# A change to a kernel

A Trainium2 kernel in raw Bass. Each change is traced through the code before it is run; then its result is given, and at the end why.

## The inputs

From the reference program:

~~~python
D_MODEL = 1024
BATCH = 1
SEQ = 256
DEPTH = 2
HEAD_DIM = 64
NORM_EPS = 1e-6
NEG = -1e30
N_EVEN = (DEPTH + 1) // 2
N_ODD = DEPTH // 2
A_HEADS = 8
A_PATTERNS = ((128, 1), (512, 4), (2048, 16))
A_WIDTH = A_HEADS * HEAD_DIM
B_HEADS = 8
B_Q_LORA = D_MODEL // 4
B_KV_LORA = D_MODEL // 8
B_NOPE = HEAD_DIM
B_ROPE = HEAD_DIM // 2
B_V = HEAD_DIM
B_QBLOCK = 128
ROPE_THETA = 10000.0
B_WIDTH = B_HEADS * B_V
IN_E_WIDTH = 3 * A_WIDTH + B_Q_LORA + B_KV_LORA + B_ROPE
MIX_E_WIDTH = A_WIDTH + B_WIDTH
C_HEADS = D_MODEL // HEAD_DIM
C_WIDTH = C_HEADS * HEAD_DIM
GRID_W = 64
NA_ROWS = 8
NA_COLS = 16
NA_KEY_COLS = 2 * NA_COLS
D_FF = ((8 * D_MODEL // 3 + 255) // 256) * 256
N_EXPERTS = 8
TOP_K = 2
D_FF_EXPERT = 7 * D_MODEL // 2
kernel_name = "hybrid_dilated_mla_natten_moe_encoder"
_drawn_inputs = setup_inputs
def setup_inputs(seed: int = 0) -> dict:
    key = jax.random.key(seed)
    keys = iter(jax.random.split(key, 32))
    f32 = jnp.float32
    def normal(shape, fan_in):
        return jax.random.normal(next(keys), shape, f32) * (fan_in ** -0.5)
    def gain(shape):
        return 1.0 + 0.05 * jax.random.normal(next(keys), shape, f32)
    return {
        "x": jax.random.normal(next(keys), (BATCH, SEQ, D_MODEL), f32),
        "ln_mix_e": gain((N_EVEN, D_MODEL)),
        "w_in_e": normal((N_EVEN, D_MODEL, IN_E_WIDTH), D_MODEL),
        "mla_q_norm": gain((N_EVEN, B_Q_LORA)),
        "mla_w_uq": normal((N_EVEN, B_Q_LORA, B_HEADS * (B_NOPE + B_ROPE)), B_Q_LORA),
        "mla_kv_norm": gain((N_EVEN, B_KV_LORA)),
        "mla_w_ukv": normal((N_EVEN, B_KV_LORA, B_HEADS * (B_NOPE + B_V)), B_KV_LORA),
        "w_out_e": normal((N_EVEN, MIX_E_WIDTH, D_MODEL), MIX_E_WIDTH),
        "ln_ffn_e": gain((N_EVEN, D_MODEL)),
        "ffn_w_gate": normal((N_EVEN, D_MODEL, D_FF), D_MODEL),
        "ffn_w_up": normal((N_EVEN, D_MODEL, D_FF), D_MODEL),
        "ffn_w_down": normal((N_EVEN, D_FF, D_MODEL), D_FF),
        "ln_mix_o": gain((N_ODD, D_MODEL)),
        "na_w_qkv": normal((N_ODD, D_MODEL, 3 * C_WIDTH), D_MODEL),
        "na_rpb": 0.1 * jax.random.normal(next(keys), (N_ODD, C_HEADS, 2 * NA_ROWS - 1, 2 * NA_COLS - 1), f32),
        "na_w_out": normal((N_ODD, C_WIDTH, D_MODEL), C_WIDTH),
        "ln_ffn_o": gain((N_ODD, D_MODEL)),
        "moe_router": normal((N_ODD, D_MODEL, N_EXPERTS), D_MODEL),
        "moe_w_gate": normal((N_ODD, N_EXPERTS, D_MODEL, D_FF_EXPERT), D_MODEL),
        "moe_w_up": normal((N_ODD, N_EXPERTS, D_MODEL, D_FF_EXPERT), D_MODEL),
        "moe_w_down": normal((N_ODD, N_EXPERTS, D_FF_EXPERT, D_MODEL), D_FF_EXPERT),
        "ln_final": gain((D_MODEL,)),
    }
def setup_inputs(seed=0):
    import zlib
    import numpy as np
    out = dict(_drawn_inputs(seed))
    spreads = {}
    factors = {'mla_q_norm': 4.611,
     'mla_kv_norm': 3.174,
     'ln_mix_o': 4.27,
     'na_rpb': 3.966,
     'ln_ffn_o': 3.456}
    for name, (base, spread) in spreads.items():
        noise = np.random.default_rng([zlib.crc32(name.encode()), seed]).standard_normal(out[name].shape)
        drawn = base * np.exp(spread * noise) if base else spread * noise
        out[name] = __import__('jax').numpy.asarray(drawn.astype(out[name].dtype))
    for name, factor in factors.items():
        out[name] = (out[name] * factor).astype(out[name].dtype)
    return out
~~~

## The kernel

This version passes the check below. Parts that the changes do not touch are left out, as marked.

~~~python
from contextlib import ExitStack
import numpy as np
import concourse.bass as bass
from concourse import mybir
ALU = mybir.AluOpType
ACT = mybir.ActivationFunctionType
F32 = mybir.dt.float32
F32R = mybir.dt.float32r
BF16 = mybir.dt.bfloat16
I32 = mybir.dt.int32
U32 = mybir.dt.uint32
AX_X = mybir.AxisListType.X
P = 128
D = 1024
SEQ = 256
T = SEQ // P
KD = D // P
# ... lines 18 to 23 left out
QL, KVL, ROPE = 256, 128, 32
BK = HD + ROPE
# ... lines 26 to 37 left out
SMALL = 64
BIG_V, SMALL_V = (0, 2, 3, 5, 7), (1, 4, 6)
# ... lines 40 to 45 left out
        for v, after in zip(SMALL_V, SMALL_AFTER):
# ... lines 47 to 70 left out
SLOTS = 96
SWEEPS = -(-SEQ // SLOTS)
# ... lines 73 to 77 left out
U_MOE = U_OUT1 + 4
IN_COLS = [(3 * A_W, QL), (3 * A_W + QL, KVL + ROPE)] + [(256 * i, 256) for i in range(6)]
X_TILES = {1: 0, 2: 4, 3: 8, 4: 12}
# ... lines 81 to 83 left out
SCAT_BANK = (6, 7, 2, 3)
# ... lines 85 to 89 left out
C_ID, C_TRI, C_IOTA, C_ONES = 1152, 1280, 1408, 1696
# ... lines 91 to 124 left out
class Unit:
    def __init__(self, s, k=0, part=None, behind=PARTS):
        self.s, self.k, self.own, self.behind = s, k, part, behind
    def count(self, ahead=0):
        return self.k * RING + (self.s + 1 + ahead)
    def early(self, back):
        return isinstance(self.k, int) and self.s < back
    @property
    def raw(self):
        return self.s % RING
    @property
    def part(self):
        return self.s % PARTS if self.own is None else self.own
    def filled(self):
        return self.k * 16 + 16 * (self.s // RING + 1)
def trunk(nc, x, ln_mix_e, w_in_e, mla_q_norm, mla_w_uq, mla_kv_norm, mla_w_ukv, w_out_e,
          ln_ffn_e, ffn_w_gate, ffn_w_up, ffn_w_down, ln_mix_o, na_w_qkv, na_rpb, na_w_out,
          ln_ffn_o, moe_router, moe_w_gate, moe_w_up, moe_w_down, ln_final, gain_cols, tables, out):
    with ExitStack() as ctx:
        def sb(name, shape, dt=F32):
            return ctx.enter_context(nc.sbuf_tensor(name, shape, dt))
        def sem(name):
            return ctx.enter_context(nc.semaphore(name))
# ... lines 148 to 150 left out
        xres = sb("xres", [P, T, D])
        xn = sb("xn", [P, T, D])
# ... lines 153 to 157 left out
        gain_t = sb("gain_t", [P, 4, KD])
# ... lines 159 to 169 left out
        qk_hi = sb("qk_hi", [P, 4096], F32R)
        qk_lo = sb("qk_lo", [P, 4096], F32R)
        arena = sb("arena", [P, 8928])
        banks = ctx.enter_context(nc.psum_tensor("banks", [P, 8, HALF], F32))
        ident = tab[:, C_ID:C_ID + P]
        ones = tab[:, C_ONES:C_ONES + P]
        def part_of(offset, n):
            return arena[:, offset:offset + n]
# ... lines 178 to 181 left out
        qa_t = [padded(w, AH // 2) for w in (qk_hi, qk_lo)]
        ka_t = [heads_of(w, 2048, 1024, AH // 2) for w in (qk_hi, qk_lo)]
        qc_t = [padded(w, CH // 2) for w in (qk_hi, qk_lo)]
# ... lines 185 to 187 left out
        lat_t = [[heads_of(w, 3072, 1024, 2)[:, h, :] for h in range(2)]
                 + [v.rearrange("p k s -> p (k s)")[:, 512 * h:512 * h + 512] for h in range(4)]
                 + [hid_w[:, h, :] for h in range(2)]
                 for w, v, hid_w in ((qk_hi, t_hi, h_hi), (qk_lo, t_lo, h_lo))]
        va = part_of(0, 1024).rearrange("p (t c) -> p t c", t=T)
        ql = part_of(1024, 512).rearrange("p (t c) -> p t c", t=T)
        qn = part_of(1536, 512).rearrange("p (t c) -> p t c", t=T)
        kl = part_of(2048, 320).rearrange("p (t c) -> p t c", t=T)
        kvn = part_of(2368, 256).rearrange("p (t c) -> p t c", t=T)
        k_tmp_a = xn[:, 0, :].rearrange("p (i a s) -> p i a s", i=2, a=2)
        k_tmp_c = xn[:].rearrange("p t (i a s) -> p (t i) a s", i=2, a=2)
        diag = xn[:, 1, 0:2 * P].rearrange("p (t c) -> p t c", t=T)
        k_tmp = part_of(2624, 128).rearrange("p (n t c) -> p n t c", n=4, t=T)
        k_pe = part_of(2752, 64).rearrange("p (t c) -> p t c", t=T)
        kvn_t = part_of(2816, 256)
        ukv = part_of(3072, 1024)
        uq = part_of(4096, 1536).rearrange("p (k c) -> p k c", k=2)
        k_tok = part_of(5632, 1536).rearrange("p (t h c) -> p t h c", t=T, h=BH)
        vb = part_of(7168, 1024).rearrange("p (t h c) -> p t h c", t=T, h=BH)
        qn_t = part_of(1024, 512).rearrange("p (k s) -> p k s", k=2)
        q_tmp = part_of(1024, 1024).rearrange("p (n t h c) -> p n t h c", n=4, t=T, h=BH)
        q_tok = part_of(4096, 1536).rearrange("p (t h c) -> p t h c", t=T, h=BH)
        bias_a = [part_of(o, 512) for o in (8192, 3072, 3584, 1024, 1536, 2048, 2560)]
        prob = part_of(4096, 2048).rearrange("p (b s) -> p b s", b=4)
        prob_t = part_of(6144, 1024).rearrange("p (b s) -> p b s", b=2)
        turned = [prob_t[:, i, :] for i in range(2)]
        turned_c = turned + [xn[:, t, HALF:D] for t in range(T)]
# ... lines 215 to 221 left out
        vc = part_of(0, 2048).rearrange("p (t c) -> p t c", t=T)
        rpb = [part_of(o, 8 * RPB_RUN).rearrange("p (h f) -> p h f", h=8) for o in (2048, 7168)]
        gain_rows = [part_of(7424, D), part_of(3072, D)]
        act_g = part_of(0, 512)
# ... lines 226 to 232 stand in the diff
        t_big = [(t_hi[:, :, 0:P], t_lo[:, :, 0:P]),
# ... lines 234 to 240 stand in the diff
        logits = r[:, 0:16].rearrange("p (t e) -> p t e", t=T)
        top_v = r[:, 16:32].rearrange("p (t e) -> p t e", t=T)
        top_f = r[:, 32:48].rearrange("p (t e) -> p t e", t=T)
        one_ab = r[:, 48:80].rearrange("p (t c e) -> p t c e", t=T, c=2)
        gate = r[:, 80:96].rearrange("p (t e) -> p t e", t=T)
        mask = r[:, 96:112].rearrange("p (t e) -> p t e", t=T)
        place = r[:, 112:128].rearrange("p (t e) -> p t e", t=T)
# ... lines 248 to 253 left out
        rows_d =  nc.dram_tensor("x_rows", (SEQ, D), F32, kind="Internal").ap()
        x_tok = part_of(5120, 1024)
        pick_x = part_of(6144, T * SLOTS).rearrange("p (t s) -> p t s", t=T)
        row_i = sb("row_i", [P, 1], U32)
        sum_d = [nc.dram_tensor(f"moe_sum{i}", (SEQ + P, D), F32, kind="Internal").ap() for i in range(SWEEPS)]
        y_tok = part_of(6400, 1024)
# ... lines 260 to 265 left out
        sort = part_of(1024, 512)
# ... lines 267 to 295 left out
        tab_b = sem("tab_b")
        ident_in, w0_full, w0_hi, w0_lo = sem("ident_in"), sem("w0_full"), sem("w0_hi"), sem("w0_lo")
# ... lines 298 to 304 stand in the diff
        ss_done, ms_done = sem("ss_done"), sem("ms_done")
        std_done, rstd_done, xn_ready = sem("std_done"), sem("rstd_done"), sem("xn_ready")
        t_mm, t_hi_done, t_lo_done = sem("t_mm"), sem("t_hi_done"), sem("t_lo_done")
# ... lines 308 to 316 left out
        x_tile = sem("x_tile")
        silu_done, hid_done = sem("silu_done"), sem("hid_done")
# ... lines 319 to 325 stand in the diff
        pick_step, pick_ready, gath_mm = sem("pick_step"), sem("pick_ready"), sem("gath_mm")
        gath_hi, gath_lo = sem("gath_hi"), sem("gath_lo")
        pair_mm, pair_hi, pair_lo = sem("pair_mm"), sem("pair_hi"), sem("pair_lo")
        pickc_ready = sem("pickc_ready")
        comb_mm, comb_out = sem("comb_mm"), sem("comb_out")
# ... lines 331 to 337 stand in the diff
        slot_step, slot_set, y_free, add_done = sem("slot_step"), sem("slot_set"), sem("y_free"), sem("add_done")
        idx_mm, idx_ready, x_tok_in = sem("idx_mm"), sem("idx_ready"), sem("x_tok_in")
# ... lines 340 to 346 left out
        def moe_sweep(eng, first, middle, edge, last, sweep, ahead=None):
            base = U_MOE + sweep * E * MOE_UNITS
# ... lines 349 to 362 left out
        spare = [w[:, 0:UNIT] for w in (qk_hi, qk_lo)]
# ... lines 364 to 367 left out
        def moe_unit(i):
            turn = i % (PARTS + 1)
            return Unit(U_MOE + i, 0, (U_MOE + turn) % PARTS if turn < PARTS else PARTS,
                        PARTS if i < PARTS else PARTS + 1)
        def unit_of(base, e, c, j=0):
            if isinstance(e, int) and isinstance(j, int) and base == U_MOE:
# ... lines 374 to 377 left out
        def _(sp):
            def load(u, src):
# ... lines 380 to 382 left out
                dst = raw[:, u.raw, 0:k * n].rearrange("p (k n) -> p k n", k=k)
                sp.dma_start(dst, src).then_inc(raw_full[u.raw], 16)
# ... lines 385 to 388 left out
            for t in range(T):
                sp.dma_start(xres[:, t, :], x[0, t * P:(t + 1) * P, :]).then_inc(x_in[t], 16)
# ... lines 391 to 455 left out
            for t in range(T):
                sp.wait_ge(xn_ready, XN_ROWS[4] + t + 1)
                sp.dma_start(out[0, t * P:(t + 1) * P, :], xn[:, t, :]).then_inc(out_sent, 16)
            sp.wait_ge(out_sent, 16 * T)
        @block.scalar
        def _(act):
            act.dma_start(tab[:, C_ID:C_ID + P], tables[:, C_ID:C_ID + P]).then_inc(ident_in, 16)
            act.dma_start(gain_t[:], gain_cols.rearrange("p (n k) -> p n k", n=4)).then_inc(gain_in[0], 16)
            def hi(u, n=UNIT):
                act.wait_ge(raw_full[u.raw], u.filled())
                if not u.early(PARTS):
                    act.wait_ge(used, u.count(-u.behind))
                act.copy(tile_hi(u, n), raw[:, u.raw, 0:n]).then_inc(hi_done, 1)
            def warm(func):
                act.activation(warm_out.pop(), one, func)
            def norm_stats(n, after=None):
                warm(ACT.Sqrt)
                for t in range(T):
                    if n == 0:
                        act.wait_ge(x_in[t], 16)
                    else:
                        act.wait_ge(x_tile, X_TILES[n] + t + 1)
# ... lines 478 to 483 left out
            def turned_hi(q, n, bank):
                for i in range(4):
                    act.wait_ge(t_mm, 4 * q + i + 1)
# ... lines 487 to 489 left out
                    last.then_inc(t_hi_done, 1)
# ... lines 491 to 496 left out
            def split_group_hi(q, g, bank):
                for i in range(2):
                    c = 4 * g + 2 * i
                    act.wait_ge(t_mm, 4 * q + 2 * g + i + 1)
                    act.copy(t_hi[:, c:c + 2, :],
                             banks[:, bank[i], :].rearrange("p (k s) -> p k s", k=2)).then_inc(t_hi_done, 1)
            def split_t_hi(q):
                for i in range(4):
                    act.wait_ge(t_mm, 4 * q + i + 1)
                    act.copy(t_hi[:, 2 * i:2 * i + 2, :],
                             banks[:, i, :].rearrange("p (k s) -> p k s", k=2)).then_inc(t_hi_done, 1)
# ... lines 508 to 514 left out
            for i in range(4):
                act.wait_ge(t_mm, i + 1)
                for k in (2 * i, 2 * i + 1):
                    last = act.activation(t_hi[:, k, :], banks[:, i, (k % 2) * SEQ:(k % 2 + 1) * SEQ], ACT.Copy,
                                          scale=gain_t[:, 0, k:k + 1])
                last.then_inc(t_hi_done, 1)
# ... lines 521 to 534 left out
            def in_out(i):
# ... lines 536 to 542 left out
                else:
                    act.wait_ge(rstd_done, 2)
                    for t in range(T):
                        rows_t = src[:, t, :] if i else banks[:, 4 + 3 * t, 0:QL]
# ... lines 547 to 596 left out
            def softmax(n, kind, h):
                b = n % 4
                act.wait_ge(max_ready, n + 1)
                for t in range(T):
                    src = (banks[:, S_BANK[b]] if kind == "latent" else prob_of(n)[:, b])[:, t * SEQ:(t + 1) * SEQ]
                    last = act.activation(prob_of(n)[:, b, t * SEQ:(t + 1) * SEQ], src, ACT.Exp,
                                          bias=neg_max[:, b, t:t + 1],
                                          scale=BK ** -0.5 if kind == "latent" else 1.0,
# ... lines 605 to 661 left out
            def qkv_out(i):
# ... lines 663 to 668 left out
                elif i < 8:
                    act.wait_ge(k_scaled, 2 + i - 3)
                    last = act.copy(kc_t[0][i - 4], k_tmp_c[:, i - 4])
                else:
                    act.wait_ge(rstd_done, 6)
                    for t in range(T):
                        last = act.activation(vc[:, t, 256 * (i - 8):256 * (i - 8) + 256], src[:, t, :], ACT.Copy,
                                              scale=rstd[:, t:t + 1])
# ... lines 677 to 702 left out
                    split_group_hi(4, 0, (0, 1))
            split_group_hi(4, 1, (3, 6))
            for i in range(3):
                hi(Unit(U_OUT1 + 3 + i))
# ... lines 707 to 725 stand in the diff
                    act.copy(t_hi[:, 4 * i:4 * i + 4, 0:SLOTS],
                             banks[:, 2 + i, 0:4 * SLOTS].rearrange("p (k s) -> p k s", k=4)).then_inc(gath_hi, 1)
            def first_hi(v):
                for i, b in enumerate(PAIR_BANK):
                    act.wait_ge(pair_mm, v // E * 4 + i + 1)
                    for k in range(2):
# ... lines 732 to 735 left out
                        else:
                            last = act.activation(t_hi[:, kk, 0:SLOTS], banks[:, b, cols], ACT.Copy,
                                                  scale=gain_t[:, 3, kk:kk + 1])
                    last.then_inc(pair_hi, 1)
            def silu(u, bank=4, scale=rs_s):
                act.wait_ge(used, u.count())
                act.activation(act_g[0:SLOTS], banks[0:SLOTS, bank, :], ACT.Silu, scale=scale[0:SLOTS]).then_inc(silu_done, 1)
# ... lines 743 to 748 left out
            def y_scaled(u, v, sweep):
# ... lines 750 to 752 left out
                for c in range(2):
                    act.activation(y_tok[0:SLOTS, c * HALF:(c + 1) * HALF], banks[0:SLOTS, c, :], ACT.Copy,
                                   scale=gate_s[0:SLOTS]).then_inc(y_free, 1)
# ... lines 756 to 821 left out
            def silu_small(n):
                act.wait_ge(shift_mm, 2 * small_steps(n) + 1)
                v = ORDER[n][0]
                act.activation(act_g[0:SMALL], banks[0:SMALL, 4, :], ACT.Silu,
                               scale=slot_rs[0:SMALL, v:v + 1]).then_inc(silu_done, 1)
# ... lines 827 to 840 left out
            def rows_hi(n):
# ... lines 842 to 847 left out
                else:
                    act.wait_ge(gath_mm, count + 1)
                    dst = t_big[BIG_V.index(v) % 2][0]
                    act.copy(dst[:, 4 * half:4 * half + 4, 0:SLOTS],
                             banks[:, 7, 0:4 * SLOTS].rearrange("p (k s) -> p k s", k=4)).then_inc(gath_hi, 1)
            def y_sent(n):
# ... lines 854 to 862 left out
                for c in range(2):
                    act.activation(y_tok[0:rows_v, c * HALF:(c + 1) * HALF], banks[0:rows_v, bank + c, :], ACT.Copy,
                                   scale=slot_gate[0:rows_v, v:v + 1]).then_inc(y_free, 1)
            def last_hi():
# ... lines 867 to 869 left out
                hi(moe_unit(6 * (STEPS - 1) + 5))
                comb_copy(0)
# ... lines 872 to 879 stand in the diff
            hi(moe_unit(6))
            hi(moe_unit(7))
# ... lines 882 to 926 left out
            for t in range(T):
                act.wait_ge(x_tile, X_TILES[4] + t + 1)
                act.activation(xn[:, t, :], xres[:, t, :], ACT.Square, accum_out=sums_sq[:, t:t + 1]).then_inc(ss_done, 1)
# ... lines 930 to 932 left out
        def _(dve):
# ... lines 934 to 937 left out
            def lo(u, n=UNIT):
                dve.wait_ge(hi_done, u.count())
                dve.tensor_tensor(tile_lo(u, n), raw[:, u.raw, 0:n], tile_hi(u, n).bitcast(F32),
                                  ALU.subtract).then_inc(lo_done, 1)
# ... lines 942 to 953 left out
            def turned_lo(q, n, bank):
                for i in range(4):
                    dve.wait_ge(t_hi_done, 4 * q + i + 1)
# ... lines 957 to 962 left out
            def row_factors(n):
                dve.wait_ge(ss_done, 2 * n + 2)
                dve.tensor_scalar(mean_sq[:], sums_sq[:], 1.0 / D, EPS, ALU.mult, ALU.add).then_inc(ms_done, 2)
# ... lines 966 to 972 left out
            def split_group_lo(q, g, bank):
                for i in range(2):
                    c = 4 * g + 2 * i
                    dve.wait_ge(t_hi_done, 4 * q + 2 * g + i + 1)
                    dve.tensor_tensor(t_lo[:, c:c + 2, :], banks[:, bank[i], :].rearrange("p (k s) -> p k s", k=2),
                                      t_hi[:, c:c + 2, :].bitcast(F32), ALU.subtract).then_inc(t_lo_done, 1)
            def split_t_lo(q):
                for i in range(4):
                    dve.wait_ge(t_hi_done, 4 * q + i + 1)
                    dve.tensor_tensor(t_lo[:, 2 * i:2 * i + 2, :],
                                      banks[:, i, :].rearrange("p (k s) -> p k s", k=2),
                                      t_hi[:, 2 * i:2 * i + 2, :].bitcast(F32), ALU.subtract).then_inc(t_lo_done, 1)
            dve.wait_ge(gain_in[0], 16)
            for i in range(4):
                dve.wait_ge(t_hi_done, i + 1)
# ... lines 988 to 994 left out
                dve.tensor_tensor(w_lo[:, 0, cut], raw[:, 0, cut], w_hi[:, 0, cut].bitcast(F32),
                                  ALU.subtract).then_inc(w0_lo if i < 3 else lo_done, 1)
            dve.wait_ge(ss_done, 2)
            dve.tensor_scalar(mean_sq[:], sums_sq[:], 1.0 / D, EPS, ALU.mult, ALU.add).then_inc(ms_done, 2)
# ... lines 999 to 1008 left out
            def rest(dst, dst_hi, bank, n_out):
                dve.wait_ge(proj_out, n_out)
                dve.tensor_tensor(dst, banks[:, bank, :].rearrange("p (a b) -> p a b", a=2), dst_hi.bitcast(F32),
                                  ALU.subtract).then_inc(qk_rest, 1)
# ... lines 1013 to 1020 left out
            def in_rest(i):
                if i < 4:
                    rest_queries(qa_t, i - 2, 4 + i % 4, i + 1)
                else:
                    c = slice(2 * (i - 4), 2 * (i - 4) + 2)
                    dve.wait_ge(proj_out, i + 1)
                    dve.tensor_tensor(ka_t[1][:, c, :], k_tmp_a[:, i - 4], ka_t[0][:, c, :].bitcast(F32),
                                      ALU.subtract).then_inc(qk_rest, 1)
# ... lines 1029 to 1088 left out
            def lat_lo(h):
                dve.wait_ge(lat_a, 6 + h)
                dve.tensor_tensor(lat_t[1][h][0:BK, :], banks[0:BK, 7, :], lat_t[0][h][0:BK, :].bitcast(F32),
                                  ALU.subtract).then_inc(lat_v, 1)
# ... lines 1093 to 1154 left out
            def residual(bank, u):
                dve.wait_ge(used, u + 1)
                for t in range(T):
                    both = xres[:, t, :].rearrange("p (a b) -> p a b", a=2)
                    dve.tensor_tensor(both, both, banks[:, bank + 2 * t:bank + 2 * t + 2, :],
                                      ALU.add).then_inc(x_tile, 1)
            def residual_by_half(n, bank, u, factor=None):
                for c in range(2):
# ... lines 1163 to 1166 left out
                    for t in range(T):
                        cols = xres[:, t, c * HALF:(c + 1) * HALF]
                        out_half = banks[:, bank[2 * t + c], :]
                        if factor is None:
                            dve.tensor_tensor(cols, cols, out_half, ALU.add).then_inc(x_tile, 1)
                        else:
                            dve.scalar_tensor_tensor(out=cols, in0=out_half, scalar=factor[:, t:t + 1], in1=cols,
                                                     op0=ALU.mult, op1=ALU.add).then_inc(x_tile, 1)
# ... lines 1175 to 1180 left out
            def ffn_dve(u_g, u_u, j, jj):
# ... lines 1182 to 1189 left out
                dve.tensor_tensor(h_lo[:, jj, :], hid[:], h_hi[:, jj, :].bitcast(F32),
                                  ALU.subtract).then_inc(h_lo_done, 1)
# ... lines 1192 to 1205 left out
            def rest_keys(u):
                dve.wait_ge(proj_out, 12 + u + 1)
                dve.tensor_tensor(kc_t[1][u], k_tmp_c[:, u], kc_t[0][u].bitcast(F32), ALU.subtract).then_inc(qk_rest, 1)
# ... lines 1209 to 1231 left out
            head_group(3, 512)
            split_group_lo(4, 1, (3, 6))
# ... lines 1234 to 1248 stand in the diff
            dve.tensor_copy(logits_t, banks[0:E, 0, 0:SEQ]).then_inc(lt_out, 1)
            dve.wait_ge(route_mm, 1)
# ... lines 1251 to 1260 left out
            dve.tensor_tensor(top_w[:, :, 0], top_v[:, :, 1], top_v[:, :, 0], ALU.subtract).then_inc(route_step, 1)
# ... lines 1262 to 1268 left out
            dve.tensor_tensor(mask_m[:], one_ab[:, :, 0, :], one_ab[:, :, 1, :], ALU.add).then_inc(route_v, 1)
            dve.tensor_tensor(mask[:], one_ab[:, :, 0, :], one_ab[:, :, 1, :], ALU.add).then_inc(route_m, 1)
            dve.wait_ge(rstd_done, 8)
            dve.tensor_tensor(top_w[:, :, 0], top_w[:, :, 0], rstd[:], ALU.mult).then_inc(route_v, 1)
# ... lines 1273 to 1275 left out
            dve.scalar_tensor_tensor(out=place[:], in0=banks[:, 6, 0:16].rearrange("p (t e) -> p t e", t=T),
                                     scalar=1.0, in1=mask[:], op0=ALU.add, op1=ALU.mult).then_inc(route_step, 1)
            dve.wait_ge(route_step, 6)
            dve.tensor_scalar(place[:], place[:], -1.0, None, ALU.add).then_inc(route_v, 1)
            dve.wait_ge(route_v, 3)
            for t in range(T):
                last = dve.tensor_scalar(pick[:, t, :], tab[:, C_IOTA:C_IOTA + SLOTS], place[:, t, 0:1], None,
# ... lines 1283 to 1291 left out
            for t in range(T):
                last = dve.tensor_scalar(gate[:, t, :], one_ab[:, t, 0, :], top_w[:, t, 2:3], None, ALU.mult)
# ... lines 1294 to 1298 left out
            last.then_inc(route_v, 1)
            def gather_lo(v, sweep):
                for i in range(2):
                    dve.wait_ge(gath_hi, (v - sweep) * 2 + (i - 1))
                    dve.tensor_tensor(t_lo[:, 4 * i:4 * i + 4, 0:SLOTS],
                                      banks[:, 2 + i, 0:4 * SLOTS].rearrange("p (k s) -> p k s", k=4),
                                      t_hi[:, 4 * i:4 * i + 4, 0:SLOTS].bitcast(F32), ALU.subtract).then_inc(gath_lo, 1)
# ... lines 1306 to 1327 left out
            def hid_t_lo(s, slot=0):
                dve.wait_ge(h_hi_done, s + (FFN_STEPS + 1))
                dve.tensor_tensor(inner(h_lo, slot), turned_in(), inner(h_hi, slot).bitcast(F32),
                                  ALU.subtract).then_inc(h_lo_done, 1)
# ... lines 1332 to 1346 left out
            def y_split(v):
                for c in range(2):
                    cols = slice(c * HALF, (c + 1) * HALF)
                    dve.wait_ge(y_out, v * 2 + (c + 1))
                    dve.tensor_tensor(y_lo[0:SLOTS, cols], banks[0:SLOTS, c, :], y_hi[0:SLOTS, cols].bitcast(F32),
                                      ALU.subtract).then_inc(y_rest, 1)
            def add_y(v):
                dve.wait_ge(gate_ready, v + 1)
                for i, (t, c) in enumerate(((0, 0), (1, 0), (0, 1), (1, 1))):
                    dve.wait_ge(scat_mm, v * 4 + (i + 1))
                    cols = xres[:, t, c * HALF:(c + 1) * HALF]
# ... lines 1358 to 1369 left out
            def ahead(e, sweep):
                slot_turn(e + sweep * E, sweep)
# ... lines 1372 to 1382 stand in the diff
                slot_rows(sweep * E)
                slot_norm(sweep * E, sweep * E * MOE_STEPS)
# ... lines 1385 to 1438 left out
            def sort_experts():
# ... lines 1440 to 1465 left out
                dve.tensor_tensor(place_o, place[:], extra.unsqueeze(1).broadcast_to([P, T, E]), ALU.add)
# ... lines 1467 to 1469 left out
                dve.wait_ge(route_v, 4)
                dve.tensor_tensor(spread, each, gate[:].unsqueeze(2).broadcast_to([P, T, E, E]),
# ... lines 1472 to 1492 left out
            def hid_lo(n):
                dve.wait_ge(h_hi_done, n + (FFN_STEPS + 1))
                if ORDER[n][0] in SMALL_V:
                    dve.tensor_tensor(h_small[:, :, SMALL:2 * SMALL],
                                      banks[:, 6, 0:4 * SMALL].rearrange("p (k s) -> p k s", k=4),
                                      h_small[:, :, 0:SMALL].bitcast(F32), ALU.subtract).then_inc(h_lo_done, 1)
                else:
                    dve.tensor_tensor(inner(h_lo, 0), turned_in(), inner(h_hi, 0).bitcast(F32),
                                      ALU.subtract).then_inc(h_lo_done, 1)
            def rows_lo(n):
                v, half = TURN_AT[n]
                count = turned_count(n)
                if half is None:
                    dve.wait_ge(gath_hi, count + 2)
                    dve.tensor_tensor(t_small[:, :, SMALL:2 * SMALL],
                                      banks[:, 7, :].rearrange("p (k s) -> p k s", k=KD),
                                      t_small[:, :, 0:SMALL].bitcast(F32), ALU.subtract).then_inc(gath_lo, 2)
                else:
                    dve.wait_ge(gath_hi, count + 1)
                    ks = slice(4 * half, 4 * half + 4)
                    high, rest = t_big[BIG_V.index(v) % 2]
# ... lines 1514 to 1523 stand in the diff
            dve.wait_ge(idx_ready, 1)
            gated(0, 5, slot_rs[:, 0:1])
# ... lines 1526 to 1570 left out
            dve.engine_nop().then_inc(x_tile, 2)
            norm_apply(4, 0)
        @block.tensor
        def _(pe):
# ... lines 1575 to 1581 left out
            def transpose_xn(q, before):
                for t in range(T):
                    pe.wait_ge(xn_ready, before + t + 1)
                    for i in range(4):
# ... lines 1586 to 1589 left out
                        if t == T - 1:
                            last.then_inc(t_mm, 1)
            def turn_group(g, bank):
                for i in range(2):
# ... lines 1594 to 1598 left out
                    last.then_inc(t_mm, 1)
            def columns(u, bank, n, transposed, split=None):
                pe.wait_ge(lo_done, u.count())
                hi_w, lo_w = unit_parts(u, KD, n)
                for m in range(2):
                    cut = slice(m * P, (m + 1) * P)
                    dst = banks[:, bank, m * 256:m * 256 + (256 if transposed else n)]
# ... lines 1606 to 1637 left out
            def turn_x(n, bank):
                for c in range(2):
                    for t in range(T):
                        pe.wait_ge(x_tile, 4 * (n - 1) + 2 * c + t + 1)
                        for k in range(4):
# ... lines 1643 to 1645 left out
                            if t == T - 1 and k % 2 == 1:
                                last.then_inc(t_mm, 1)
# ... lines 1648 to 1656 left out
            for t in range(T):
                pe.wait_ge(x_in[t], 16)
                for i in range(4):
# ... lines 1660 to 1662 left out
                    if t == T - 1:
                        last.then_inc(t_mm, 1)
# ... lines 1665 to 1726 left out
            def scores(n, kind, h):
# ... lines 1728 to 1751 left out
                for t in range(T):
                    dst = banks[:, b, t * SEQ:(t + 1) * SEQ]
# ... lines 1754 to 1891 left out
            turn_group(1, (3, 6))
            out_proj(U_OUT1, 4, (1, 2, 3))
            turn_x(3, 3)
            pe.wait_ge(router_in, 16)
# ... lines 1896 to 1901 stand in the diff
            pe.wait_ge(lt_out, 1)
            for t in range(T):
# ... lines 1904 to 1906 left out
            pe.wait_ge(route_v, 1)
# ... lines 1908 to 1915 left out
            def gather(v, sweep):
                pe.wait_ge(pick_ready, sweep + 1)
# ... lines 1918 to 1926 stand in the diff
                pe.wait_ge(pickx_ready, v + 1)
                pe.wait_ge(rs_in, 1)
# ... lines 1929 to 1975 left out
            def scatter(v, s):
# ... lines 1977 to 1979 left out
                for i, (t, c) in enumerate(((0, 0), (1, 0), (0, 1), (1, 1))):
# ... lines 1981 to 1983 left out
                    dst, lhs = banks[:, SCAT_BANK[i], :], comb[0:SLOTS, t * P:(t + 1) * P]
                    pe.matmul(dst, lhs, y_hi[0:SLOTS, cols], start=True, stop=False)
                    pe.matmul(dst, lhs, y_lo[0:SLOTS, cols], start=False, stop=True).then_inc(scat_mm, 1)
# ... lines 1987 to 1991 left out
            def ahead(e, sweep):
                slots(e + sweep * E + 1)
# ... lines 1994 to 2000 stand in the diff
                moe_down(base, [(0, 8 + i, 0) for i in range(2)], s, start=True)
                turn_hid(s + 1)
# ... lines 2003 to 2045 left out
            def step_gate_up(n, bank=4, gathered=False, between=None):
                v = ORDER[n][0]
                for i in range(4):
# ... lines 2049 to 2055 left out
                    for k in range(4):
# ... lines 2057 to 2059 left out
                        dst = banks[:, bank + i // 2, :]
                        if v in SMALL_V:
                            pe.matmul(dst, t_small[:, kk, :], hi_w[:, k, :], start=kk == 0, stop=False)
                            last = pe.matmul(dst, t_small[:, kk, :], lo_w[:, k, :], start=False, stop=kk == KD - 1)
                        else:
                            high, rest = t_big[BIG_V.index(v) % 2]
                            last = three(dst, high[:, kk, :], rest[:, kk, :], hi_w[:, k, :], lo_w[:, k, :], kk == 0,
# ... lines 2067 to 2075 left out
            def step_down(n, which=(0, 1)):
                v, j = ORDER[n]
                first_unit = 6 * (n + 1) + 2
                if v in SMALL_V:
# ... lines 2080 to 2084 left out
                    for i in which:
                        u = moe_unit(first_unit + i)
                        pe.wait_ge(lo_done, u.count())
                        hi_w, lo_w = unit_parts(u, 2, D)
# ... lines 2089 to 2097 left out
                else:
# ... lines 2099 to 2101 left out
                    moe_down(U_MOE, [(0, first_unit + i, 0) for i in range(2)], n, start=j == 0,
                             stop=j == MOE_STEPS - 1, which=which)
            def step_turn(n):
                if ORDER[n][0] in SMALL_V:
                    pe.wait_ge(hid_done, n + (FFN_STEPS + 1))
                    for k in range(4):
                        last = pe.transpose(banks[:, 6, k * SMALL:(k + 1) * SMALL], hid[0:SMALL, k * P:(k + 1) * P],
                                            ident[0:SMALL, 0:SMALL])
# ... lines 2110 to 2116 stand in the diff
            step_down(0)
            step_turn(1)
# ... lines 2119 to 2139 left out
            last(E - 1, U_MOE, 0)
# ... lines 2141 to 2148 left out
        def _(pool):
# ... lines 2150 to 2156 left out
            for w in (qk_hi, qk_lo):
# ... lines 2158 to 2191 left out
            pool.dma_start(gain_rows[1], over_partitions(ln_ffn_o, D)).then_inc(gain_in[3], 16)
            pool.dma_start(gain_rows[0], over_partitions(ln_final, D)).then_inc(gain_in[4], 16)
            pool.memset(shift[:, P - SMALL:P].bitcast(F32), 0.0)
            pool.tensor_copy(shift[:, 0:SMALL], ident[:, P - SMALL:P]).then_inc(shift_set, 1)
            def pick_rows(e, v, places, tables_v):
                if v:
                    pool.wait_ge(pickx_ready, v)
                    pool.wait_ge(idx_mm, v)
                of_gate, of_place = tables_v
                pool.tensor_copy(token_in[:, :, 1:2], of_gate[:, :, e:e + 1])
                pool.tensor_copy(place_x.unsqueeze(2), of_place[:, :, e:e + 1]).then_inc(pickx_step, 1)
                pool.wait_ge(pickx_step, v + 1)
                for t in range(T):
                    last = pool.tensor_scalar(pick_x[:, t, :], places, place_x[:, t:t + 1], None, ALU.is_equal)
                last.then_inc(pickx_ready, 1)
# ... lines 2207 to 2213 left out
            def add_rows(v, sweep):
                n = v - sweep
                pool.wait_ge(sum_init, (sweep + 1) * 16 * (T + 1))
# ... lines 2217 to 2222 left out
            def all_sent(sweep, of_place, of_gate, places):
                pool.tensor_copy(place_e.unsqueeze(2), of_place[:, :, E - 1:E]).then_inc(pick_step, 1)
                pool.wait_ge(pick_step, 2 * sweep + 1)
                for t in range(T):
                    last = pool.tensor_scalar(pick_c[:, t, :], places, place_e[:, t:t + 1], None, ALU.is_equal)
                last.then_inc(pickc_ready, 1)
                pool.tensor_copy(gate_e.unsqueeze(2), of_gate[:, :, E - 1:E]).then_inc(gate_ready, 1)
                for t in range(T):
                    pool.dma_start(xres[:, t, :], sum_d[sweep][t * P:(t + 1) * P, :]).then_inc(sum_back, 16)
            def experts(sweep):
                places = tab[:, C_IOTA + SLOTS * sweep:C_IOTA + SLOTS * (sweep + 1)]
                pool.wait_ge(y_add, 4 * sweep + 1)
                for t in range(T):
                    pool.dma_start(xn[:, t, :], rows_d[t * P:(t + 1) * P, :]).then_inc(again_in, 16)
                pool.tensor_copy(place_e.unsqueeze(2), place_o[:, :, 0:1]).then_inc(pick_step, 1)
                pool.wait_ge(pick_step, 2 * sweep)
                for t in range(T):
                    last = pool.tensor_scalar(pick[:, t, :], places, place_e[:, t:t + 1], None, ALU.is_equal)
                last.then_inc(pick_ready, 1)
                pick_rows(0, sweep * E, places, (gate, place_o))
                for t in range(T + 1):
                    pool.dma_start(sum_d[sweep][t * P:(t + 1) * P, :], xres[:, t % T, :]).then_inc(sum_init, 16)
                pick_rows(1, sweep * E + 1, places, (gate, place_o))
                for e in range(1, E):
                    move_rows(sweep * E + e, sweep * (E - 1) + e - 1)
                    if e + 1 < E:
                        pick_rows(e + 1, sweep * E + e + 1, places, (gate, place_o))
                    add_rows(sweep * E + e - 1, sweep)
                all_sent(sweep, place_o, gate, places)
# ... lines 2252 to 2259 left out
            def add_first(v):
                q = SENT.index(v)
                rows_v = SMALL if v in SMALL_V else SLOTS
                pool.wait_ge(sum_init, 16 * (T + 1))
                pool.wait_ge(y_free, 2 * q + 2)
                pool.indirect_dma_start(out=sum_d[0], out_offset=bass.IndirectOffsetOnAxis(
                    ap=slot_row[0:rows_v, v:v + 1], axis=0), in_=y_tok[0:rows_v], in_offset=None,
                    compute_op=ALU.add).then_inc(sum_in, 16)
                pool.wait_ge(sum_in, 16 * q + 16)
# ... lines 2269 to 2285 stand in the diff
                        v = SLOT_AT[n + 1]
                        pick_rows(v, v, places, (gate_v, place_v))
# ... lines 2288 to 2291 left out
                all_sent(0, place_v, gate_v, places)
# ... lines 2293 to 2304 left out
def kernel(**inputs):
# ... lines 2306 to 2322 left out
    by_step = inputs["moe_w_down"].reshape(E, MOE_STEPS, 2, 2, P, D).transpose(0, 1, 2, 4, 3, 5)
# ... lines 2324 to 2327 left out
    y = nc.dram_tensor("out_y", (1, SEQ, D), F32, kind="ExternalOutput").ap()
# ... lines 2329 to 2331 left out
~~~

## The check

Each version is built for the chip and then run in the instruction-level simulator with its race detector on. The run must end, and the outputs must be finite and agree with the reference within bounds. A version can fail by a data race, a semaphore race, a deadlock, NaN or inf, wrong values, a read of memory that it has not written, or a refusal by the build. The simulator fills memory that was never written with NaN and refuses most reads of bytes that still belong to an earlier tile. The race detector takes semaphore waits and drains, with what follows from them, as order. Queue order serves between TensorE's matmuls and transposes, except in the row-tile case below; on another engine it does not order a compute instruction's write after an earlier compute instruction's read, whatever the distance. It also counts as data races, when nothing orders them, two engines on one PSUM bank and 32-partition quadrant, reads included; two matmuls from different row tiles of one tiling mode into one bank and quadrant; and two Pool instructions in which different Q7 cores both read or both write the same 16 partitions, the cores being counted from each operand's start partition. A wait on an engine's compute instruction covers its earlier compute instructions. Most reads of SBUF or PSUM bytes last written under another tensor's name are refused, padding included.

## Change 1, to the kernel above

~~~diff
--- before.py
+++ after.py
@@ -226,7 +226,6 @@
         hid = part_of(512, 512)
         logits_t = hid[0:E, 0:SEQ]
         x_t = part_of(1024, 2048).rearrange("p (k s) -> p k s", k=KD)
-        xn_split = [w[:, 0:T * D].rearrange("p (t c) -> p t c", t=T) for w in (qk_hi, qk_lo)]
         y_hi, y_lo = (w[:, T * D:T * D + D] for w in (qk_hi, qk_lo))
         low = [qk_lo[:, 3072 + HALF * i:3072 + HALF * (i + 1)] for i in range(2)]
         shift = qk_hi[:, 3584:3584 + P]
@@ -234,7 +233,7 @@
                  tuple(kc_rest[:, i, :].rearrange("p (k s) -> p k s", k=KD) for i in range(2))]
         t_small = t_hi[:, :, P:2 * P]
         h_small = h_hi[:, 1, :].rearrange("p (k s) -> p k s", k=4)
-        pick = qk_hi[:, 3072:3072 + T * SLOTS].rearrange("p (t s) -> p t s", t=T)
+        pick = part_of(8448, T * SLOTS).rearrange("p (t s) -> p t s", t=T)
         comb = qk_hi[:, 3328:3584]
         pick_c = part_of(4608, T * SLOTS).rearrange("p (t s) -> p t s", t=T)
         r = part_of(4864, 256)
@@ -298,7 +297,7 @@
         warm_z, diag_ready, row_mm, row_out = sem("warm_z"), sem("diag_ready"), sem("row_mm"), sem("row_out")
         k_scaled = sem("k_scaled")
         rank_in = sem("rank_in")
-        lt_mm, lt_out = sem("lt_mm"), sem("lt_out")
+        lt_mm, lt_out, x_odd = sem("lt_mm"), sem("lt_out"), sem("x_odd")
         route_m = sem("route_m")
         rs_in, rs_set, xg_ready = sem("rs_in"), sem("rs_set"), sem("xg_ready")
         half_mm, gate_scaled = sem("half_mm"), sem("gate_scaled")
@@ -319,7 +318,7 @@
         h_hi_done, h_lo_done = sem("h_hi_done"), sem("h_lo_done")
         route_v, route_mm, route_a = sem("route_v"), sem("route_mm"), sem("route_a")
         over_set = sem("over_set")
-        again_in, again_hi, again_lo = sem("again_in"), sem("again_hi"), sem("again_lo")
+        again_in = sem("again_in")
         sort_step, experts_set, sorted_set = sem("sort_step"), sem("experts_set"), sem("sorted_set")
         shift_set, low_set, shift_mm = sem("shift_set"), sem("low_set"), sem("shift_mm")
         y_low_set, y_shift_mm = sem("y_low_set"), sem("y_shift_mm")
@@ -331,7 +330,6 @@
         ht_mm = sem("ht_mm")
         y_out, y_rest = sem("y_out"), sem("y_rest")
         scat_mm, y_add, gate_ready = sem("scat_mm"), sem("y_add"), sem("gate_ready")
-        xn_hi_done, xn_lo_done = sem("xn_hi_done"), sem("xn_lo_done")
         route_step = sem("route_step")
         rows_out, pickx_step, pickx_ready = sem("rows_out"), sem("pickx_step"), sem("pickx_ready")
         sum_init, sum_in, sum_back = sem("sum_init"), sem("sum_in"), sem("sum_back")
@@ -707,19 +705,18 @@
             warm(ACT.Sqrt)
             for i in range(4):
                 act.wait_ge(t_mm, 20 + i + 1)
-                for k in (2 * i, 2 * i + 1):
-                    last = act.activation(x_t[:, k, :], banks[:, 3 + i, (k % 2) * SEQ:(k % 2 + 1) * SEQ], ACT.Copy,
-                                          scale=gain_t[:, 3, k:k + 1])
-                last.then_inc(t_hi_done, 1)
+                act.activation(x_t[:, 2 * i, :], banks[:, 3 + i, 0:SEQ], ACT.Copy,
+                               scale=gain_t[:, 3, 2 * i:2 * i + 1]).then_inc(t_hi_done, 1)
             for t in range(T):
                 act.activation(part_of(5120 + D * t, D), xres[:, t, :], ACT.Square, accum_out=sums_sq[:, t:t + 1]).then_inc(ss_done, 1)
             act.wait_ge(ms_done, 8)
             act.activation(std[:], mean_sq[:], ACT.Sqrt).then_inc(std_done, 2)
             warm(ACT.Exp)
+            hi(moe_unit(2))
             act.wait_ge(route_v, 2)
             act.activation(top_w[:, :, 1], top_w[:, :, 0], ACT.Exp).then_inc(route_a, 1)
             warm(ACT.Silu)
-            hi(Unit(U_MOE + 2))
+            hi(moe_unit(3))
             def gather_hi(v, sweep):
                 for i in range(2):
                     act.wait_ge(gath_mm, (v - sweep) * 2 + (i - 1))
@@ -872,8 +869,7 @@
                 hid_t_hi(STEPS - 1, 1)
                 y_copy(moe_unit(6 * (STEPS - 1) + 5))
             first_hi(0)
-            act.wait_ge(pair_mm, 4)
-            for i in (3, 4, 5):
+            for i in (4, 5):
                 hi(moe_unit(i))
             act.wait_ge(idx_ready, 1)
             silu(moe_unit(3), 4, slot_rs[:, 0:1])
@@ -1234,15 +1230,11 @@
             for i in range(3):
                 lo(Unit(U_OUT1 + 3 + i))
             residual_by_half(3, OUT_BANK, U_OUT1 + 3)
-            def x_lo(t):
-                dve.wait_ge(xn_hi_done, t + 1)
-                dve.tensor_tensor(xn_split[1][:, t, :], xres[:, t, :], xn_split[0][:, t, :].bitcast(F32),
-                                  ALU.subtract).then_inc(xn_lo_done, 1)
-            dve.wait_ge(x_tile, X_TILES[4])
-            for t in range(T):
-                dve.tensor_copy(xn_split[0][:, t, :], xres[:, t, :]).then_inc(xn_hi_done, 1)
-            x_lo(0)
-            x_lo(1)
+            for i in range(4):
+                k = 2 * i + 1
+                dve.wait_ge(t_mm, 20 + i + 1)
+                dve.tensor_scalar(x_t[:, k, :], banks[:, 3 + i, SEQ:2 * SEQ], gain_t[:, 3, k:k + 1], None,
+                                  ALU.mult).then_inc(x_odd, 1)
             dve.wait_ge(ss_done, 8)
             dve.tensor_scalar(mean_sq[:], sums_sq[:], 1.0 / D, EPS, ALU.mult, ALU.add).then_inc(ms_done, 2)
             dve.wait_ge(lt_mm, 1)
@@ -1372,11 +1364,6 @@
                 dve.wait_ge(slot_set, e + (sweep - 1) * (E - 1) + 1)
                 slot_rows(e + sweep * E + 1)
             def first(base, sweep):
-                dve.wait_ge(again_in, 16 * T * sweep)
-                dve.tensor_copy(xn_split[0][:], xn[:]).then_inc(again_hi, 1)
-                dve.wait_ge(again_hi, sweep)
-                dve.tensor_tensor(xn_split[1][:], xn[:], xn_split[0][:].bitcast(F32),
-                                  ALU.subtract).then_inc(again_lo, 1)
                 first_lo(sweep * E)
                 for c in range(4):
                     lo(unit_of(base, 0, c))
@@ -1514,10 +1501,10 @@
                     dve.tensor_tensor(rest[:, ks, 0:SLOTS],
                                       banks[:, 7, 0:4 * SLOTS].rearrange("p (k s) -> p k s", k=4),
                                       high[:, ks, 0:SLOTS].bitcast(F32), ALU.subtract).then_inc(gath_lo, 1)
+            lo(moe_unit(2))
             first_lo(0)
-            lo(moe_unit(2))
+            lo(moe_unit(3))
             sort_experts()
-            lo(moe_unit(3))
             slot_all(0)
             lo(moe_unit(4))
             lo(moe_unit(5))
@@ -1896,6 +1883,8 @@
             for k in range(KD):
                 if k % 2 == 0:
                     pe.wait_ge(t_hi_done, 20 + k // 2 + 1)
+                else:
+                    pe.wait_ge(x_odd, k // 2 + 1)
                 last = pe.matmul(banks[0:E, 0, 0:SEQ], router[:, k, :], x_t[:, k, :], start=(k == 0), stop=(k == KD - 1))
             last.then_inc(lt_mm, 1)
             keep_busy(7, 3)
@@ -1918,9 +1907,8 @@
                 for k in range(KD):
                     dst = banks[:, PAIR_BANK[k // 2], (k % 2) * SLOTS:(k % 2 + 1) * SLOTS]
                     for t in range(T):
-                        for i in range(2):
-                            last = pe.matmul(dst, xn_split[i][:, t, k * P:(k + 1) * P], pick[:, t, :],
-                                             start=(t == 0 and i == 0), stop=(t == 1 and i == 1))
+                        rows_t = (xn if sweep else xres)[:, t, k * P:(k + 1) * P]
+                        last = pe.matmul(dst, rows_t, pick[:, t, :], start=(t == 0), stop=(t == 1))
                     if k % 2 == 1:
                         last.then_inc(pair_mm, 1)
             def slots(v):
@@ -1994,7 +1982,7 @@
             def first(base, sweep):
                 s = sweep * E * MOE_STEPS
                 pe.wait_ge(y_add, sweep * 4 + 1)
-                pe.wait_ge(again_lo, sweep)
+                pe.wait_ge(again_in, 16 * T * sweep)
                 gather(sweep * E, sweep)
                 gate_up(base, [(0, i, 0) for i in range(4)], sweep * E, slot=sweep * E)
                 gate_up(base, [(0, 4 + i, 0) for i in range(4)], bank=2, between=s)
@@ -2110,7 +2098,6 @@
                     last.then_inc(ht_mm, 1)
                 else:
                     turn_hid(n)
-            pe.wait_ge(xn_lo_done, T)
             gather(0, 0)
             step_gate_up(0, gathered=True)
             step_gate_up(1, bank=2, between=0)
@@ -2269,17 +2256,17 @@
                 pool.engine_nop().then_inc(add_done, 1)
             def experts_first():
                 places = tab[:, C_IOTA:C_IOTA + SLOTS]
-                pool.wait_ge(route_v, 4)
                 pool.wait_ge(x_tile, X_TILES[4])
-                pick_rows(0, 0, places, (gate, place))
-                for t in range(T + 1):
-                    pool.dma_start(sum_d[0][t * P:(t + 1) * P, :], xres[:, t % T, :]).then_inc(sum_init, 16)
                 pool.wait_ge(gain_in[3], 16)
                 for t in range(T):
                     pool.tensor_tensor(xn[:, t, :], xres[:, t, :], gain_rows[1], ALU.mult).then_inc(xg_ready, 1)
                 for t in range(T):
                     pool.wait_ge(xg_ready, t + 1)
                     pool.dma_start(rows_d[t * P:(t + 1) * P, :], xn[:, t, :]).then_inc(rows_out, 16)
+                for t in range(T + 1):
+                    pool.dma_start(sum_d[0][t * P:(t + 1) * P, :], xres[:, t % T, :]).then_inc(sum_init, 16)
+                pool.wait_ge(route_v, 4)
+                pick_rows(0, 0, places, (gate, place))
                 pool.wait_ge(sorted_set, 1)
                 for n in range(1, STEPS):
                     if n + 1 in SLOT_AT:
~~~

### Trace

1. The diff, in order.
 - `xn_split` (qk_hi/qk_lo columns 0..2047) is deleted.
 - `pick` moves from qk_hi 3072.. to arena 8448..8639 and becomes F32.
 - Semaphore `x_odd` is added; `again_hi`, `again_lo`, `xn_hi_done` and `xn_lo_done` go.
 - ScalarE: the `x_t` copy keeps only even k. `hi(moe_unit(2))` and `hi(moe_unit(3))` are placed around the gate Exp, and `act.wait_ge(pair_mm, 4)` goes.
 - VectorE: the xres splits go. Four `tensor_scalar` instructions write odd k of `x_t` from banks 3..6. The sweep split goes, and `lo` of units 2 and 3 is reordered.
 - TensorE: the router matmul waits on `x_odd`. The gather reads xres or xn directly. `first` waits on `again_in`, and the `xn_lo_done` wait goes.
 - Pool: xn/rows_d/sum_d work comes before `route_v` 4 and `pick_rows`.

2. Space and dtype of `pick`. 8448 + 2*96 = 8640, inside the arena's 8928. `gain_rows[0]` covers 7424..8447, so it ends exactly where `pick` starts. `bias_a[0]` covers 8192..8703 but belongs to the first attention. Other arena views in left-out lines are not visible. The name remains `arena`, so no foreign-name read arises. Gather operands are now F32 (xres or xn) with F32 `pick`; the kernel already feeds xres to TensorE in `turn_x`, so no new dtype mix is formed here.

3. Accumulation in the gather. For each k, t=0 has start and t=1 has stop. Two k values share one bank at columns 0..95 and 96..191. Does the second start hurt the first group? k=0 is finished when k=1 starts, and per the Trainium skill's PSUM page a start clears bits, not data. This closes.

4. Who orders xres before the sweep-0 gather now that `pe.wait_ge(xn_lo_done, T)` is gone? `gather` keeps `pe.wait_ge(pick_ready, sweep + 1)`. The `pick` writes of sweep 0 are VectorE instructions after `residual_by_half(3, ...)` on that engine. The increment itself is in a left-out line, but if it sits on those writes it covers the residual. The later overwrite of xres by `sum_back` follows `y_free`, whose ScalarE producer comes after `first_hi(0)` and its `pair_mm` waits. Ordered.

5. Later sweeps: `pe.wait_ge(again_in, 16 * T * sweep)` demands 32, then 64. Pool issues two DMAs of 16 per sweep. The next pair is issued only after `y_add` reaches 4*sweep+1, which follows TensorE's earlier gather. The full total is awaited, so neither an early increment nor an overwrite of xn passes unnoticed.

6. The weight pieces. `moe_unit(i)` sends turn PARTS to `spare`, qk columns 0..2047, formerly held until `pair_mm` 4. Is the early write safe? With `xn_split` gone the gather no longer reads there. PARTS is in a left-out line; taking 3, unit 3 has behind 4, so `hi` waits for used >= U_MOE+4-4 = U_MOE. That covers all output-projection units, which TensorE runs after the attention reads. Unit 2 waits for used >= U_MOE+3-3 = U_MOE as well. `hi_done` order is U_MOE+1, 2, 3, 4, 5, and VectorE's `lo` order matches. ScalarE's unit 2 needs only loads and TensorE's already issued projection before `route_v` 2, so no cycle shows.

7. Pool's reordering. `pool.wait_ge(x_tile, X_TILES[4])` is 12, the end of residual 3, and it precedes the xn multiply. `pick_rows(0, ...)` still comes after `route_v` 4. The sum_d DMAs only read xres. No conflict appears in the printed lines.

8. The router input. `turn_x(3, 3)` increments `t_mm` after k odd of t=1, so value 20+i+1 marks bank 3+i complete with both halves. For i=0: ScalarE waits `t_mm` 21 and reads `banks[:, 3, 0:SEQ]`. VectorE waits `dve.wait_ge(t_mm, 20 + i + 1)`, also 21, and reads `banks[:, 3, SEQ:2 * SEQ]`. A bank row is 512 fp32 (2 KiB), so columns 0..255 and 256..511 lie in the same bank, on all 128 partitions, hence all four quadrants.

9. Does anything order the two reads? ScalarE's copy increments `t_hi_done`; VectorE's new loop does not wait on it. VectorE increments `x_odd`; only TensorE waits on that. ScalarE's stretch before the copy is `warm(ACT.Sqrt)` and the `t_mm` wait. VectorE's stretch is the residual, whose `x_tile` increments precede the transposes, and then the same wait. Both engines are released by the same increment. The earlier splits differ: `split_t_lo` and `split_group_lo` wait `t_hi_done` before VectorE touches the bank ScalarE has read.

10. The same for i=1 (bank 4, value 22) and i=3 (bank 6, value 24): equal waits, equal bank, no edge. If one engine runs ahead, different i may separate the accesses in time, but nothing enforces it, and at i=0 both start on the same event. The PSUM page of the Trainium skill says ScalarE read against VectorE read in one bank and quadrant raises the collision, even at disjoint columns. The check counts reads too.

11. The router matmul itself is fed properly: even k waits `t_hi_done` 20+k/2+1, and odd k waits `x_odd` k//2+1, reaching 4 at k=7. `t_hi_done` still gains four, so later counts hold. The values in `x_t` would be right apart from the collision.

12. Weighing. The gather, spare pieces, sweep waits and Pool order close on the printed lines. The unordered pair of reads on banks 3..6 stands on every schedule and occurs before the routing. The forecast is a data race by PSUM bank conflict between ScalarE and VectorE at the `x_t` copy.

Verdict before the run: it fails with a data race (chance of passing: 5 in 100).

### Result

The version failed with a data race.

~~~text
PsumBankConflict: PSUM bank conflict (core 0): Activation READ(banks) and the earlier DVE READ(banks) both use PSUM bank 3, partitions 0-31, and nothing orders them: the earlier instruction is DVE instruction #323 and engine Activation is only synchronized with DVE instructions through #320.
Prior Instruction I-5102 : DVE TensorScalarPtr wait:S[t_mm]>=21 out=[dt.float32@arena_set+1280:[[8928, 128], [1, 256]]] in=[dt.float32@banks_set+1792:[[4096, 128], [1, 256]], dt.float32@gain_t_set+25:[[32, 128], [1, 1]]] op0=AluOpType.mult reverse0=False op1=AluOpType.bypass reverse1=False apply_transpose=False is_tensor_scalar_addr=False is_scalar_tensor_tensor=False is_tensor_tensor_scan=False negate_second_output=False  update:S[x_odd]++1
Current Instruction I-2420 : ACT Activation wait:S[t_mm]>=21 out=[dt.float32@arena_set+1024:[[8928, 128], [1, 256]]] in=[dt.float32@banks_set+1536:[[4096, 128], [1, 256]], 0, dt.float32@gain_t_set+24:[[32, 128], [1, 1]], 0] func=ActivationFunctionType.Copy  update:S[t_hi_done]++1
~~~

## Trying a fix

Steps 8 and 9 found this fault. The message's VectorE `TensorScalarPtr` #323, updating `x_odd`, and the ScalarE copy, updating `t_hi_done`, both wait only for `t_mm` 21 and read bank 3. Step 10's pairs share it; `t_hi_done` must order the VectorE read.

~~~diff
--- before.py
+++ after.py
@@ -1233,5 +1233,5 @@
             for i in range(4):
                 k = 2 * i + 1
-                dve.wait_ge(t_mm, 20 + i + 1)
+                dve.wait_ge(t_hi_done, 20 + i + 1)
                 dve.tensor_scalar(x_t[:, k, :], banks[:, 3 + i, SEQ:2 * SEQ], gain_t[:, 3, k:k + 1], None,
                                   ALU.mult).then_inc(x_odd, 1)
~~~

Each VectorE read now follows the ScalarE copy from the same bank, and through that copy's `t_mm` wait it follows the transposes. ScalarE's copies wait for nothing from this loop, so no cycle arises, and the counts 21 to 24 match TensorE's own waits. The remaining risk is a second fault in the moved `pick`, the earlier weight pieces or Pool's new order, where arena lines left out could matter. Chance of passing: 83 in 100.

The patched version passed the check.

The run confirms the one changed wait. The patched version, not run on a chip, cures the fault: each VectorE read now starts after ScalarE's copy from that bank has completed, and the split of even and odd k stays. It gives up the overlap of the two reads within one bank; ScalarE may still read the next bank meanwhile.

## Why change 1 failed

The deciding rule is that no two engines may access one PSUM bank and 32-partition quadrant without order between them, reads included; it stands in the check and on the PSUM page. In the passing kernel ScalarE read both halves of each bank and VectorE read neither. A chip would be harmed if the reads overlap: the Trainium skill's PSUM page reports `PSUM_COLLISION` and wrong data for such reads, even at disjoint columns.

The trace in hindsight. Steps 8 and 9 decided it. Step 9 is wrong on one side point: the transposes into bank 3 wait only for `x_tile` 9 and 10, so the residual's second-half adds (`c` = 1) need not precede `t_mm` 21, and step 10's start of both engines on the same event at i=0 is not assured; the missing edge is unaffected. Steps 2 and 4 rested on left-out lines (other arena views, the increment of `pick_ready`), and step 6 took PARTS as 3 from a left-out line. The patched version leaves the new place of `pick`, the direct gather, the moved weight pieces and the Pool order untouched and passes, so the check found no fault there; on a chip they are not run.

To carry over. When a PSUM evacuation is shared between ScalarE and VectorE, convert each access's columns to a bank and check that any two accesses by different engines to one bank and 32-partition quadrant, reads included, are ordered; where they are not, add a semaphore between them or give each engine its own banks or quadrants.
